# A change to a kernel

A Trainium2 kernel in Tile for eight cores. Each change is traced through the code before it is run; then its result is given, and at the end why.

## The inputs

From the reference program:

~~~python
D_MODEL = 1024
BATCH = 1
SEQ = 256
DEPTH = 1
W_MIX = 1024
N_BRANCH = 3
W_A = W_MIX
H_A = 4
DH_A = W_A // H_A
MLSTM_CHUNK = 64
QK_CONV = 4
W_B = W_MIX
CONF_K = 31
W_C = W_MIX
H_C = 8
DH_C = W_C // H_C
G_C = 2
HPG_C = H_C // G_C
KV_W = G_C * DH_C
CMP_LEN = 32
CMP_STRIDE = 16
CMP_HIDDEN = 256
SLC_LEN = 64
N_SLC = 16
WINDOW = 512
NSA_QBLOCK = 64
NEG = -1e30
IN_SPLITS = (W_A, W_A, W_A, W_A, W_A, H_A, H_A,
             W_B, W_B, W_B,
             W_C, KV_W, KV_W, KV_W, KV_W, KV_W, KV_W, 3 * H_C, W_C,
             N_BRANCH * D_MODEL)
N_IN = sum(IN_SPLITS)
F_GATE_OFFSET = 5 * W_A + H_A
kernel_name = 'hybrid_mlstm_conformer_nsa_trunk'
_first_inputs = setup_float32
_narrow_inputs = setup_float32
~~~

The reference program's inputs, by name, type and shape, before any split over the cores:

~~~text
x: bfloat16 [1, 256, 1024]
c: bfloat16 [1, 1024]
w_ada: bfloat16 [1, 1024, 3072]
b_ada: bfloat16 [1, 3072]
norm_pre: bfloat16 [1, 1024]
norm_post: bfloat16 [1, 1024]
w_in: bfloat16 [1, 1024, 14880]
b_in: bfloat16 [1, 14880]
mlstm_conv_w: bfloat16 [1, 4, 2048]
mlstm_conv_b: bfloat16 [1, 2048]
mlstm_norm: bfloat16 [1, 1024]
conf_dw_w: bfloat16 [1, 31, 1024]
conf_dw_b: bfloat16 [1, 1024]
conf_ln_g: bfloat16 [1, 1024]
conf_ln_b: bfloat16 [1, 1024]
nsa_cmp_pe: bfloat16 [1, 2, 32, 128]
nsa_cmp_w1: bfloat16 [1, 2, 4096, 256]
nsa_cmp_w2: bfloat16 [1, 2, 256, 128]
w_branch: bfloat16 [1, 3, 1024, 1024]
w_out: bfloat16 [1, 1024, 1024]
~~~

## The kernel

This version passes the check below. Lines that stand in the diff are not repeated here, as marked.

~~~python
import ml_dtypes
import numpy as np
import concourse.bass as bass
from concourse import mybir
BF = mybir.dt.bfloat16
F32 = mybir.dt.float32
OP = mybir.AluOpType
ACT = mybir.ActivationFunctionType
AX = mybir.AxisListType
GROUP = [list(range(8))]
AQ, AK, AV, AO, AZ, AI = 0, 1024, 2048, 3072, 4096, 5120
BA, BB, BZ = 5128, 6152, 7176
CQ, CKC, CKS, CG, CZ, MG = 8200, 9224, 9736, 10760, 10784, 11808
def input_shard_spec():
    eight = ("core_a", "core_b", "hbm")
    return {
        "w_ada": (None, None, eight),
        "b_ada": (None, eight),
        "w_branch": (None, None, None, eight),
        "w_out": (None, None, eight),
    }
def kernel(tc, ins, outs):
    nc = tc.nc
    ds = bass.ds
    pe, dve, act, pool, sp = nc.tensor, nc.vector, nc.scalar, nc.gpsimd, nc.sync
    import contextlib
    stack = contextlib.ExitStack()
    cst = stack.enter_context(tc.sbuf_pool(name="cst", bufs=1))
    psp = stack.enter_context(tc.psum_pool(name="psp", bufs=8))
    def sb(shape, dt, name):
# ... lines 31 to 36 stand in the diff
    gg = pid // 4
    dq = pid % 4
    w_in = ins["w_in"][0]
    b_in = ins["b_in"][0]
    wk = w_in.rearrange("(k p) n -> p k n", p=128)
    DEP = mybir.DependencyInfo(mybir.DependencyClass.Sync, mybir.DependencyReason.DATA)
    bulk = []
    def load(dst, src, eng=None):
        d = (eng or sp).dma_start(out=dst, in_=src)
        if len(bulk) >= 3:
            tc.add_manual_dep(d.ins, bulk[-3].ins.name, DEP, reason="pace")
        bulk.append(d)
    pp = np.arange(128)[:, None]
    cc = np.arange(384)[None, :]
    n15 = np.arange(15)[None, :]
    tb_bf = np.concatenate([np.eye(128), np.where(cc - 128 <= pp, 0.0, -1e30),
                            pp <= np.arange(128)[None, :], 16 * n15 + 31 <= pp, 16 * n15 + 31 <= pp + 128], 1)
# ... lines 54 to 87 stand in the diff
    MT = sb([128, 8, 256], BF, "MT")
    OSQ = sb([128, 8, 2], F32, "OSQ")
    FIN = sb([128, 2, 1024], BF, "FIN")
    shared = [ada, KV, partg, UST, YA, YB, YC, MT, OSQ, FIN]
    coll = stack.enter_context(tc.collective(replica_groups=GROUP, shared_outs=[t[:] for t in shared], sems=len(shared)))
# ... lines 93 to 100 stand in the diff
    def rows(i, n, src, eng=pool):
        eng.dma_start(out=srow[i:i + n, :], in_=src)
    def brows(lo, n, off, cols):
        return b_in[lo:lo + 1024 * n].rearrange("(j m) -> j m", m=1024)[:, ds(off, cols)]
    cw = ins["mlstm_conv_w"][0]
    cb = ins["mlstm_conv_b"][0]
    rows(33, 31, ins["conf_dw_w"][0][:, ds(pid * 128, 128)])
    rows(17, 16, cw.rearrange("t (j m) -> (t j) m", m=1024)[:, ds(hh * 256, 256)].rearrange("j (a b) -> j a b", b=128))
# ... lines 109 to 173 stand in the diff
        return colh[:, i:i + 1]
    def cq_(i):
# ... lines 176 to 187 stand in the diff
    dve.scalar_tensor_tensor(s1[:], adaf[:, 8:16], 1.0, gpre, OP.add, OP.mult)
    hT = hTp[:, :, 4:260]
    for kk in range(8):
        src = tps_[kk // 4][:, kk % 4].rearrange("p t n -> p (t n)")
        if kk % 2 == 0:
# ... lines 193 to 208 stand in the diff
    w1 = sb([128, 8, 256], BF, "w1")
    w1v = ins["nsa_cmp_w1"][0].rearrange("j (l4 li d) h -> j li d l4 h", li=4, d=128)
    load(w1[:], w1v[ds(gg, 1), ds(dq, 1)].rearrange("j li d l4 h -> (j li d) l4 h"))
    w_ak = wload("w_ak", hh * 256 + AK, 256)
    w_aq = wload("w_aq", hh * 256 + AQ, 256)
    sp.dma_start(out=brow[0:1, BR_V:BR_V + 768].rearrange("p (j m) -> p j m", m=256), in_=brows(AV, 3, hh * 256, 256).unsqueeze(0))
    w_cq = wload("w_cq", pid * 128 + CQ, 128)
    w_av = wload("w_av", hh * 256 + AV, 256)
    selall = sb([32, 30], BF, "selall")
    sp.dma_start(out=selall[:], in_=selm[:, :])
    w2 = sb([128, 2, 2, 128], BF, "w2")
    load(w2[:].rearrange("p j a d -> p (j a) d"), ins["nsa_cmp_w2"][0].rearrange("j (a p) d -> p (j a) d", p=128))
    w_bz = wload("w_bz", pid * 128 + BZ, 128)
    w_ao = wload("w_ao", hh * 256 + AO, 256)
    sp.dma_start(out=brow[0:1, BR_N:BR_N + 256], in_=ins["mlstm_norm"][0:1, ds(hh * 256, 256)])
    w_az = wload("w_az", hh * 256 + AZ, 256)
    w_cz = wload("w_cz", pid * 128 + CZ, 128)
    w_mg = [wload(f"w_mg{b}", pid * 128 + MG + 1024 * b, 128) for b in range(3)]
    w_br = [sb([128, 8, 128], BF, f"w_br{b}") for b in range(3)]
    for b in (1, 0, 2):
        wsrc = ins["w_branch"][0, b]
        if b == 0:
            load(w_br[b][:].rearrange("p (h e) n -> p h e n", e=2), wsrc.rearrange("(h p e) n -> p h e n", h=4, e=2))
        else:
            load(w_br[b][:], wsrc.rearrange("(p k) n -> p k n", k=8))
    sp.dma_start(out=brow[0:1, BR_P:BR_P + 128], in_=ins["norm_post"][0:1, ds(pid * 128, 128)])
    xs = sb([128, 2, 128], BF, "xs")
    sp.dma_start(out=xs[:], in_=xr[:, :, ds(pid * 128, 128)])
    w_o = sb([128, 8, 128], BF, "w_o")
    load(w_o[:], ins["w_out"][0].rearrange("(p k) n -> p k n", k=8))
# ... lines 239 to 252 stand in the diff
    def hall(k):
# ... lines 254 to 284 stand in the diff
        for c in range(2):
            dve.tensor_copy(XL[:, 4 * c:4 * c + 4, 15 * g:15 * g + 15].rearrange("p l n -> p n l"),
                            cpb[:, g, 4 * c:4 * c + 60].rearrange("p (n l) -> p n l", l=4))
    sg = ps([128, 2, 32])
    for t in range(2):
# ... lines 290 to 295 stand in the diff
    gf = sb([128, 2, 1], F32, "gf")
    gc = sb([128, 2, 3], F32, "gc")
    dve.tensor_copy(gi[:], sgs[:, :, ds(hh, 1)])
    dve.tensor_copy(gf[:], sgs[:, :, ds(hh + 4, 1)])
    dve.tensor_copy(gc[:], sgs[:, :, ds(pid * 3 + 8, 3)])
    gfa = sb([128, 2], F32, "gfa")
    gf2 = gf[:].rearrange("p a b -> p (a b)")
    gi2 = gi[:].rearrange("p a b -> p (a b)")
    dve.scalar_tensor_tensor(gfa[:], gf2, -1.0, gf2, OP.mult, OP.max)
    gfe = sb([128, 2], F32, "gfe")
    act.activation(gfe[:], gfa[:], ACT.Exp, scale=-1.0)
    gfl = sb([128, 2], F32, "gfl")
    act.activation(gfl[:], gfe[:], ACT.Ln, bias=1.0)
    lf = sb([128, 2], F32, "lf")
# ... lines 310 to 342 stand in the diff
    pe.matmul(B_ps[:, 1:2], lhsT=ones_f[:], rhs=lf[:, 0:1], start=False, stop=True)
    Bs = sb([128, 2], F32, "Bs")
    dve.tensor_copy(Bs[:], B_ps[:])
    ga = sb([128, 2], F32, "ga")
# ... lines 347 to 369 stand in the diff
        dve.tensor_scalar(R[:, k, :], identf, ga[:, k:k + 1], None, OP.mult)
    A_ps = ps([128, 256])
    for k in range(2):
        pe.matmul(A_ps[:, 128 * k:128 * k + 128], lhsT=ones_f[:], rhs=R[:, k, :], start=True, stop=False)
        pe.matmul(A_ps[:, 128 * k:128 * k + 128], lhsT=ident, rhs=own_neg[:, 128 * k:128 * k + 128], start=False, stop=True)
    Mx = sb([128, 1], F32, "Mx")
    dve.reduce_max(Mx[:], A_ps[:], axis=AX.X)
    negM = sb([128, 1], F32, "negM")
    dve.tensor_scalar(negM[:], Mx[:], 0.0, -1.0, OP.max, OP.mult)
    Dm = sb([128, 256], F32, "Dm")
# ... lines 380 to 400 stand in the diff
    dve.tensor_copy(KVo[:, 2:4, :], KVv[:, 2:4, ds(gg, 1), :].rearrange("p t g n -> p t (g n)"))
    sums = sb([128, 2, 3], F32, "sums")
    nmx = sb([128, 2, 3], F32, "nmx")
    pbig = {}
    for a in range(2):
        sps = ps([128, 384])
        for t in range(2):
            o = 128 * t
            n = 128 * (t + 1)
            pe.matmul(sps[:, o:o + n], lhsT=cqs[:, 128 * t:128 * t + 128], rhs=KVo[:, 2 * a, 0:n], start=True, stop=False)
            pe.matmul(sps[:, o + n - 128:o + n], lhsT=ident, rhs=cneg, start=False, stop=True)
            dve.reduce_max(nmx[:, t, 1 + a:2 + a], sps[:, o:o + n], axis=AX.X, negate=True)
            p = sb([128, 256], BF, f"pb{a}{t}")
# ... lines 414 to 435 stand in the diff
            for q in range(4):
                pe.matmul(hid_ps[:, j, m, :], lhsT=partg[:, 4 * j + q, 128 * m:128 * m + 128], rhs=sel[:],
                          start=(q == 0), stop=(q == 3))
    hx = hid_ps[:].rearrange("p j m n -> p (j m n)")
    h2 = sb([128, 60], F32, "h2")
    act.activation(h2[:], hx, ACT.Square)
    dve.tensor_scalar(h2[:], h2[:], 0.044715, 1.0, OP.mult, OP.add)
    dve.tensor_tensor(h2[:], h2[:], hx, OP.mult)
    ht = sb([128, 60], F32, "ht")
    act.activation(ht[:], h2[:], ACT.Tanh, scale=0.7978845608028654)
    hid = sb([128, 2, 2, 15], BF, "hid")
    dve.scalar_tensor_tensor(hid[:].rearrange("p j m n -> p (j m n)"), ht[:], 1.0, hx, OP.add, OP.mult)
    kcp = ps([128, 15])
    for m in range(2):
        pe.matmul(kcp[:], lhsT=w2[:, 0, m, :], rhs=hid[:, 0, m, :], start=(m == 0), stop=(m == 1))
    kcT = sb([128, 15], BF, "kcT")
    act.mul(kcT[:], kcp[:], 0.5)
# ... lines 453 to 469 stand in the diff
    dve.tensor_tensor(pce[:], pce[:], cm01, OP.mult)
    dve.tensor_reduce(sums[:, :, 0:1], pce[:], axis=AX.X, op=OP.add)
    ptp = ps([128, 2, 128], BF)
    for k in range(2):
# ... lines 474 to 485 stand in the diff
    dn = sb([128, 1], F32, "dn")
    dve.tensor_scalar(dn[:], num[:, 256:257], -1.0, emt[:], OP.mult, OP.max)
    dve.tensor_tensor(dn[:], num[:, 256:257], dn[:], OP.max)
    rinv = sb([128, 1], F32, "rinv")
    dve.reciprocal(rinv[:], dn[:])
    bst = sb([128, 6], F32, "bst")
    dve.bn_stats(bst[:], num[:, 0:256])
    mv = sb([128, 2], F32, "mv")
    dve.bn_aggr(mv[:], bst[:])
    vv = sb([128, 1], F32, "vv")
    dve.scalar_tensor_tensor(vv[:], rinv[:], rinv[:], mv[:, 1:2], OP.mult, OP.mult)
    dve.tensor_scalar(vv[:], vv[:], 1e-5, None, OP.add)
    pool.tensor_tensor(vv[:], vv[:], mhalf[:, 0:1], OP.pow)
    sr = sb([128, 1], F32, "sr")
# ... lines 500 to 538 stand in the diff
    dve.scalar_tensor_tensor(fac[:], gct[:], 1.0, sums[:], OP.add, OP.mult)
    oT = ps([128, 256])
    for t in range(2):
        dve.tensor_scalar(pc[:, t, 0:15], pce[:, t, :], fac[:, t, 0:1], None, OP.mult)
        n = 128 * (t + 1)
        for a in range(2):
            dve.tensor_scalar(pbig[a, t][:, 0:n], pbig[a, t][:, 0:n], fac[:, t, 1 + a:2 + a], None, OP.mult)
        nb = 2 * (t + 1) + 1
        tpp = ps([128, 5, 128], BF)
        srcs = []
        for a in range(2):
            for b in range(t + 1):
                srcs.append((pbig[a, t][:, 128 * b:128 * b + 128], vt[:, 2 * a + b, :]))
        srcs.append((pc[:, t, :], vc[:]))
        for i, (s, _) in enumerate(srcs):
            pe.transpose(tpp[:, i, :], s, ident)
        tps = sb([128, 5, 128], BF, f"tps{t}")
        if t == 0:
            act.copy(tps[:, 0:nb, :], tpp[:, 0:nb, :])
        else:
# ... lines 559 to 585 stand in the diff
    for e in range(2):
        pe.transpose(yap[:, e, :], ya[:, e:256:2], ident)
    yaT = sb([128, 256], BF, "yaT")
    act.copy(yaT[:], yap[:].rearrange("p e n -> p (e n)"))
    bcast(YA[:], yaT[:])
    czp = ps([128, 256])
    proj_T(czp[:], w_cz, 0, 128, hall)
    tcz = sb([128, 256], F32, "tcz")
    act.activation(tcz[:], czp[:], ACT.Tanh, bias=ch_(8), scale=0.5)
    czb = sb([128, 256], F32, "czb")
    act.activation(czb[:], czp[:], ACT.Identity, bias=cq_(8), scale=0.25)
    Gc = sb([128, 256], F32, "Gc")
    dve.scalar_tensor_tensor(Gc[:], tcz[:], 1.0, czb[:], OP.add, OP.mult)
    yc = sb([128, 256], BF, "yc")
    dve.tensor_tensor(yc[:], oT[:], Gc[:], OP.mult)
    bcast(YC[:], yc[:], **CH8)
    sgm = []
    for b in range(3):
        mp = ps([128, 256])
        proj_T(mp[:], w_mg[b], 0, 128, hall)
        tm = sb([128, 256], F32, f"tm{b}")
        act.activation(tm[:], mp[:], ACT.Tanh, bias=ch_(9 + b), scale=0.5)
        s = sb([128, 256], F32, f"sgm{b}")
        pool.tensor_scalar(s[:], tm[:], 0.5, 0.5, OP.mult, OP.add)
        sgm.append(s)
    gcol = sb([128, 1], F32, "gcol")
    dve.tensor_copy(gcol[:], adaf[:, ds(pid + 16, 1)])
    gdiag = sb([128, 128], F32, "gdiag")
    pool.tensor_scalar(gdiag[:], identf, gcol[:], None, OP.mult)
    gps = ps([128, 2, 128])
    pe.matmul(gps[:, 0, :], lhsT=ones_f[:], rhs=gdiag[:], start=True, stop=True)
    pe.matmul(gps[:, 1, :], lhsT=ones[:], rhs=brow[:, BR_P:BR_P + 128], start=True, stop=True)
    gnp0 = sb([128, 128], F32, "gnp0")
    act.copy(gnp0[:], gps[:, 0, :])
    gnp = sb([128, 128], F32, "gnp")
    dve.tensor_tensor(gnp[:], gnp0[:], gps[:, 1, :], OP.mult)
    def brhs(b, k):
        if b == 0:
            h, e = k // 2, k % 2
            return YA[:, 2 * h:2 * h + 2, 128 * e:128 * e + 128]
        return (YB if b == 1 else YC)[:, k, :]
    mt = [sb([128, 256], F32, f"mt{b}") for b in range(3)]
    for b in (1, 0, 2):
        bp = ps([128, 256])
        for k in range(8):
            pe.matmul(bp[:], lhsT=w_br[b][:, k, :], rhs=brhs(b, k), start=(k == 0), stop=(k == 7))
        dve.tensor_tensor(mt[b][:], bp[:], sgm[b][:], OP.mult)
    m01 = sb([128, 256], F32, "m01")
    pool.tensor_tensor(m01[:], mt[0][:], mt[1][:], OP.add)
    mg = sb([128, 256], BF, "mgd")
    dve.tensor_tensor(mg[:], m01[:], mt[2][:], OP.add)
    bcast(MT[:], mg[:], **CH8)
    ops = ps([128, 2, 128])
    for t in range(2):
        for k in range(8):
            pe.matmul(ops[:, t, :], lhsT=MT[:, k, 128 * t:128 * t + 128], rhs=w_o[:, k, :], start=(k == 0), stop=(k == 7))
    osq = sb([128, 2], F32, "osq")
    oj = sb([128, 2, 128], F32, "oj")
    for t in range(2):
        act.activation(oj[:, t, :], ops[:, t, :], ACT.Square, accum_out=osq[:, t:t + 1])
    bcast(OSQ[:], osq[:])
    og = sb([128, 2, 128], F32, "og")
    for t in range(2):
        dve.tensor_tensor(og[:, t, :], ops[:, t, :], gnp[:], OP.mult)
    orr = sb([128, 2], F32, "orr")
    dve.tensor_reduce(orr[:], OSQ[:].rearrange("p r t -> p t r"), axis=AX.X, op=OP.add)
    dve.tensor_scalar(orr[:], orr[:], 1.0 / 1024, 1e-6, OP.mult, OP.add)
    pool.tensor_tensor(orr[:], orr[:], mhalf[:, 0:2], OP.pow)
    fin = sb([128, 2, 128], BF, "fin")
    for t in range(2):
        dve.scalar_tensor_tensor(fin[:, t, :], og[:, t, :], orr[:, t:t + 1], xs[:, t, :], OP.mult, OP.add)
    bcast(FIN[:], fin[:], "R p t c -> S p t (R c)")
    sp.dma_start(out=outs[0][0].rearrange("(t p) f -> p t f", p=128), in_=FIN[:])
    stack.close()
~~~

## The check

Each version is built for the chip and then run in the instruction-level simulator with its race detector on. The run must end, and the outputs must be finite and agree with the reference within bounds. A version can fail by a data race, a semaphore race, a deadlock, NaN or inf, wrong values, a read of memory that it has not written, or a refusal by the build. The simulator fills memory that was never written with NaN and refuses most reads of bytes that still belong to an earlier tile. Tile gives a tile its slot at its first write; tiles of one tag take their slots in the order in which the code first writes them, while other ready work may be reordered; a deadlock over slots is found when the kernel is built.

## Change 1, to the kernel above

~~~diff
--- before.py
+++ after.py
@@ -31,6 +31,7 @@
         return cst.tile(shape, dt, name=name)
     def ps(shape, dt=F32):
         return psp.tile(shape, dt, name="ps", tag="ps")
+    stack.enter_context(tc.manual_schedule())
     pid = nc.partition_id()
     hh = pid // 2
     qh = pid % 2
@@ -54,34 +55,55 @@
     tb_bf = nc.inline_tensor(tb_bf.astype(ml_dtypes.bfloat16), name="tb_bf")
     selm = np.concatenate([np.eye(30), np.ones((1, 30)), np.zeros((1, 30))], 0)
     selm = nc.inline_tensor(selm.astype(ml_dtypes.bfloat16), name="selm")
-    sm1 = sb([19, 128], BF, "sm1")
+    smc = sb([8, 128], BF, "smc")
+    sm1 = sb([11, 128], BF, "sm1")
     tbf = sb([128, 670], BF, "tbf")
     x_sb = sb([128, 2, 1024], BF, "x_sb")
     wada = sb([128, 8, 384], BF, "wada")
     xr = ins["x"][0].rearrange("(t p) d -> p t d", p=128)
     wadak = ins["w_ada"][0].rearrange("(k p) n -> p k n", p=128)
-    sp.dma_start(out=sm1[0:8, :], in_=ins["c"][0].rearrange("(a b) -> a b", b=128))
+    sp.dma_start(out=smc[:], in_=ins["c"][0].rearrange("(a b) -> a b", b=128))
     act.dma_start(out=tbf[:, 0:128], in_=tb_bf[:, 0:128])
-    load(wada[:, 0:4, :], wadak[:, 0:4, :])
-    pool.dma_start(out=sm1[8:16, :], in_=ins["norm_pre"][0].rearrange("(a b) -> a b", b=128))
-    pool.dma_start(out=sm1[16:19, :], in_=ins["b_ada"][0].rearrange("(a b) -> a b", b=128))
-    load(wada[:, 4:8, :], wadak[:, 4:8, :])
+    sp.dma_start(out=wada[:, 0:4, :], in_=wadak[:, 0:4, :])
     act.dma_start(out=x_sb[:, 0, :], in_=xr[:, 0, :])
-    act.dma_start(out=x_sb[:, 1, :], in_=xr[:, 1, :])
+    sp.dma_start(out=x_sb[:, 1, :], in_=xr[:, 1, :])
+    sp.dma_start(out=wada[:, 4:8, :], in_=wadak[:, 4:8, :])
+    pool.dma_start(out=sm1[0:8, :], in_=ins["norm_pre"][0].rearrange("(a b) -> a b", b=128))
+    pool.dma_start(out=sm1[8:11, :], in_=ins["b_ada"][0].rearrange("(a b) -> a b", b=128))
+    ident = tbf[:, 0:128]
+    band = tbf[:, 128:512]
+    cneg = tbf[:, 256:384]
+    cm01 = tbf[:, 640:670].rearrange("p (t n) -> p t n", t=2)
     ones = sb([128, 128], BF, "ones")
     dve.memset(ones[:], 1.0)
     brow = sb([128, 1312], BF, "brow")
-    dve.memset(brow[:], 0.0)
     ones_f = sb([128, 128], F32, "ones_f")
     dve.memset(ones_f[:], 1.0)
     mhalf = sb([128, 4], F32, "mhalf")
     dve.memset(mhalf[:], -0.5)
     hTp = sb([128, 8, 260], BF, "hTp")
     dve.memset(hTp[:, :, 0:4], 0.0)
+    dve.memset(brow[:], 0.0)
+    halo = sb([128, 2], F32, "halo")
+    dve.memset(halo[:, 0:1], 0.0)
+    dve.memset(halo[:, 1:2], 1.0)
+    XL = sb([128, 8, 32], BF, "XL")
+    dve.memset(XL[:, :, 31:32], 0.0)
+    apad = sb([128, 286], BF, "apad")
+    dve.memset(apad[:, 0:30], 0.0)
+    kpre = [sb([128, 260], BF, f"kpre{a}") for a in range(2)]
+    for a in range(2):
+        dve.memset(kpre[a][:, 0:4], 0.0)
+    V = sb([128, 2, 257], BF, "V")
+    dve.memset(V[:, :, 256:257], 1.0)
+    vc = sb([128, 128], BF, "vc")
+    dve.memset(vc[:], 0.0)
+    pc = sb([128, 2, 128], BF, "pc")
+    dve.memset(pc[:], 0.0)
     ada = sb([128, 8, 3], F32, "ada")
     KV = sb([128, 8, 256], BF, "KV")
     partg = sb([32, 8, 256], BF, "partg")
-    UST = sb([128, 8, 4], F32, "UST")
+    UST = sb([128, 2, 8, 6], F32, "UST")
     YA = sb([128, 8, 256], BF, "YA")
     YB = sb([128, 8, 256], BF, "YB")
     YC = sb([128, 8, 256], BF, "YC")
@@ -93,8 +115,9 @@
     free_sems = list(coll.sems)
     def bcast(dst, src, pattern="R p f -> S p R f", **kw):
         recv = free_sems.pop(0)
-        inc = coll.remote_dma_broadcast_einops(dst, src, remote_sem=recv, repeat=pattern, **kw)
-        coll.wait_inc(recv, inc, acquire=[dst])
+        send = coll.remote_dma_broadcast_einops(dst, src, remote_sem=recv, repeat=pattern, **kw)
+        coll.wait_inc(recv, 16, acquire=[dst])
+        return send
     CH8 = dict(pattern="R (a k) t -> S (R a) k t", sizes={"k": 8})
     NR = 76
     srow = sb([NR, 128], BF, "srow")
@@ -109,65 +132,65 @@
     rows(12, 1, b_in[ds(pid * 128 + CKS, 128)].unsqueeze(0))
     rows(4, 4, brows(BA, 4, pid * 128, 128))
     rows(0, 4, brows(AQ, 2, hh * 256, 256).rearrange("j (a b) -> j a b", b=128), act)
+    rows(64, 1, ins["conf_ln_g"][0:1, ds(pid * 128, 128)], sp)
+    rows(65, 1, ins["conf_ln_b"][0:1, ds(pid * 128, 128)], sp)
+    rows(8, 4, brows(CZ, 4, pid * 128, 128), sp)
+    w_sm = sb([128, 8, 32], BF, "w_sm")
+    sp.dma_start(out=w_sm[:, :, 0:8], in_=wk[:, :, AI:AI + 8])
+    sp.dma_start(out=w_sm[:, :, 8:32], in_=wk[:, :, CG:CG + 24])
+    warm = ps([128, 128])
+    for i in range(38):
+        pe.matmul(warm[:], lhsT=ones[:], rhs=ones[:], start=True, stop=True)
+    dummy = sb([128, 1], F32, "dummy")
+    act.activation(dummy[:], mhalf[:, 0:1], ACT.Tanh)
+    pt = ps([128, 8], BF)
+    pe.transpose(pt[:], smc[:], tbf[0:8, 0:8])
+    cT = sb([128, 8], BF, "cT")
+    dve.tensor_copy(cT[:], pt[:])
+    ada_ps = ps([128, 3])
+    pts = ps([128, 11], BF)
+    pe.transpose(pts[:], sm1[:], tbf[0:11, 0:11])
+    gb = sb([128, 11], F32, "gb")
+    dve.tensor_copy(gb[:], pts[:])
+    gpre, bada = gb[:, 0:8], gb[:, 8:11]
+    ssq = sb([128, 3], F32, "ssq")
+    junk = sb([128, 1024], BF, "junk")
+    junk2 = sb([128, 1024], BF, "junk2")
+    rs = sb([128, 2], F32, "rs")
+    xn = sb([128, 2, 1024], BF, "xn")
+    act.activation(junk[:], x_sb[:, 0, :], ACT.Square, accum_out=ssq[:, 0:1])
+    dve.tensor_scalar(rs[:, 0:1], ssq[:, 0:1], 1.0 / 1024, 1e-6, OP.mult, OP.add)
+    pool.tensor_tensor(rs[:, 0:1], rs[:, 0:1], mhalf[:, 0:1], OP.pow)
+    act.activation(junk[:, 0:512], x_sb[:, 1, 0:512], ACT.Square, accum_out=ssq[:, 1:2])
+    dve.scalar_tensor_tensor(junk2[:, 0:512], x_sb[:, 1, 512:1024], 1.0, x_sb[:, 1, 512:1024], OP.mult, OP.mult, accum_out=ssq[:, 2:3])
     rows(66, 2, b_in[ds(gg * 256 + CKC, 256)].rearrange("(a b) -> a b", b=128), act)
     rows(68, 8, ins["nsa_cmp_pe"][0].rearrange("j (a b) d -> j a b d", b=4)[ds(gg, 1), :, ds(dq, 1), :].rearrange("j a b d -> (j a) (b d)"), act)
     rows(13, 4, cb.rearrange("(j m) -> j m", m=1024)[:, ds(hh * 256, 256)].rearrange("j (a b) -> j a b", b=128), act)
-    rows(64, 1, ins["conf_ln_g"][0:1, ds(pid * 128, 128)], sp)
-    rows(65, 1, ins["conf_ln_b"][0:1, ds(pid * 128, 128)], sp)
-    rows(8, 4, brows(CZ, 4, pid * 128, 128), sp)
-    def wload(name, col, n, eng=sp):
-        t = sb([128, 8, n], BF, name)
-        load(t[:], wk[:, :, ds(col, n)], eng)
-        return t
-    w_kv = wload("w_kv", pid * 128 + CKS, 128)
-    act.dma_start(out=tbf[:, 128:670], in_=tb_bf[:, 128:670])
-    w_bb = wload("w_bb", pid * 128 + BB, 128)
-    ident = tbf[:, 0:128]
-    band = tbf[:, 128:512]
-    cneg = tbf[:, 256:384]
-    cm01 = tbf[:, 640:670].rearrange("p (t n) -> p t n", t=2)
-    warm = ps([128, 128])
-    for i in range(20):
-        pe.matmul(warm[:], lhsT=ones[:], rhs=ones[:], start=True, stop=True)
-    pt = ps([128, 19], BF)
-    pe.transpose(pt[:], sm1[:], tbf[0:19, 0:19])
-    cT = sb([128, 8], BF, "cT")
-    dve.tensor_copy(cT[:], pt[:, 0:8])
-    gb = sb([128, 11], F32, "gb")
-    dve.tensor_copy(gb[:], pt[:, 8:19])
-    gpre, bada = gb[:, 0:8], gb[:, 8:11]
-    ada_ps = ps([128, 3])
+    dve.tensor_scalar(xn[:, 0, :], x_sb[:, 0, :], rs[:, 0:1], None, OP.mult)
     for j in range(3):
         for k in range(8):
             pe.matmul(ada_ps[:, j:j + 1], lhsT=wada[:, k, 128 * j:128 * j + 128], rhs=cT[:, k:k + 1],
                       start=(k == 0), stop=(k == 7))
+    dve.tensor_scalar(rs[:, 1:2], ssq[:, 1:2], ssq[:, 2:3], 1.0 / 1024, OP.add, OP.mult)
+    dve.tensor_scalar(rs[:, 1:2], rs[:, 1:2], 1e-6, None, OP.add)
     ada_s = sb([128, 3], F32, "ada_s")
-    ssq = sb([128, 2], F32, "ssq")
-    junk = sb([128, 1024], BF, "junk")
-    junk2 = sb([128, 1024], BF, "junk2")
-    act.activation(junk[:], x_sb[:, 0, :], ACT.Square, accum_out=ssq[:, 0:1])
-    dve.scalar_tensor_tensor(junk2[:], x_sb[:, 1, :], 1.0, x_sb[:, 1, :], OP.mult, OP.mult, accum_out=ssq[:, 1:2])
-    rs = sb([128, 2], F32, "rs")
-    dve.tensor_scalar(rs[:], ssq[:], 1.0 / 1024, 1e-6, OP.mult, OP.add)
-    pool.tensor_tensor(rs[:], rs[:], mhalf[:, 0:2], OP.pow)
-    dve.tensor_tensor(ada_s[:], ada_ps[:], bada, OP.add)
+    ada_add = dve.tensor_tensor(ada_s[:], ada_ps[:], bada, OP.add)
     bcast(ada[:], ada_s[:])
-    xn = sb([128, 2, 1024], BF, "xn")
-    for t in range(2):
-        dve.tensor_scalar(xn[:, t, :], x_sb[:, t, :], rs[:, t:t + 1], None, OP.mult)
-    tps_ = []
-    for k4 in range(2):
-        tp = ps([128, 4, 2, 128], BF)
-        for k in range(4):
-            for t in range(2):
-                pe.transpose(tp[:, k, t, :], xn[:, t, 128 * (4 * k4 + k):128 * (4 * k4 + k) + 128], ident)
-        tps_.append(tp)
+    pool.tensor_tensor(rs[:, 1:2], rs[:, 1:2], mhalf[:, 0:1], OP.pow)
+    dve.tensor_scalar(xn[:, 1, :], x_sb[:, 1, :], rs[:, 1:2], None, OP.mult)
+    tps_ = [ps([128, 4, 2, 128], BF) for k4 in range(2)]
     bt = ps([128, NR], BF)
-    pe.transpose(bt[:], srow[:], tbf[0:NR, 0:NR])
+    for t in range(2):
+        for kk in range(8):
+            pe.transpose(tps_[kk // 4][:, kk % 4, t, :], xn[:, t, 128 * kk:128 * kk + 128], ident)
+        if t == 0:
+            pe.transpose(bt[:], srow[:], tbf[0:NR, 0:NR])
     col = sb([128, NR], F32, "col")
+    colh = sb([128, NR], F32, "colh")
+    colq = sb([128, NR], F32, "colq")
     dve.tensor_copy(col[:], bt[:])
-    colh = sb([128, NR], F32, "colh")
     dve.tensor_scalar(colh[:], col[:], 0.5, None, OP.mult)
+    dve.tensor_scalar(colq[:], col[:], 0.25, None, OP.mult)
     def cc_(i):
         return col[:, i:i + 1]
     def ch_(i):
@@ -176,12 +199,25 @@
         return colq[:, i:i + 1]
     ddw = sb([128, 31, 128], BF, "ddw")
     dqk = sb([128, 16, 128], BF, "dqk")
-    for i in range(12):
-        dve.tensor_scalar(ddw[:, i, :], ident, ch_(33 + i), None, OP.mult)
-    for i in range(12, 20):
-        act.activation(ddw[:, i, :], ident, ACT.Copy, scale=ch_(33 + i))
-    for i in (2, 6, 10, 14, 3, 7, 11):
-        pool.tensor_scalar(dqk[:, i, :], ident, cc_(17 + i), None, OP.mult)
+    def dd(i, eng):
+        if eng is act:
+            act.activation(ddw[:, i, :], ident, ACT.Copy, scale=ch_(33 + i))
+        else:
+            eng.tensor_scalar(ddw[:, i, :], ident, ch_(33 + i), None, OP.mult)
+    def dk(i, eng):
+        if eng is act:
+            act.activation(dqk[:, i, :], ident, ACT.Copy, scale=cc_(17 + i))
+        else:
+            eng.tensor_scalar(dqk[:, i, :], ident, cc_(17 + i), None, OP.mult)
+    colb = sb([128, 8], BF, "colb")
+    dve.tensor_copy(colb[:], col[:, 68:76])
+    dve.tensor_copy(XL[:, :, 30:31], colb[:].unsqueeze(2))
+    for i in range(0, 4):
+        dd(i, act)
+    for i in range(4, 8):
+        dd(i, dve)
+    for i in range(8, 12):
+        dd(i, pool)
     adaf = ada[:].rearrange("p a b -> p (a b)")
     shift = adaf[:, 0:8]
     s1 = sb([128, 8], F32, "s1")
@@ -193,16 +229,18 @@
             act.activation(hT[:, kk, :], src, ACT.Identity, bias=shift[:, kk:kk + 1], scale=s1[:, kk:kk + 1])
         else:
             dve.tensor_scalar(hT[:, kk, :], src, s1[:, kk:kk + 1], shift[:, kk:kk + 1], OP.mult, OP.add)
-    for i in range(20, 31):
-        dve.tensor_scalar(ddw[:, i, :], ident, ch_(33 + i), None, OP.mult)
-    def brow_load(off, n, src):
-        act.dma_start(out=brow[0:1, off:off + n], in_=src)
+    def wload(name, col, n, eng=sp):
+        t = sb([128, 8, n], BF, name)
+        load(t[:], wk[:, :, ds(col, n)], eng)
+        return t
+    w_kv = sb([128, 8, 128], BF, "w_kv")
+    bulk.append(sp.dma_start(out=w_kv[:], in_=wk[:, :, ds(pid * 128 + CKS, 128)]))
+    tc.add_manual_dep(bulk[0].ins, ada_add.ins.name, DEP, reason="behind the ada exchange")
+    w_bb = wload("w_bb", pid * 128 + BB, 128)
+    w_ba = wload("w_ba", pid * 128 + BA, 128)
+    sp.dma_start(out=tbf[:, 128:670], in_=tb_bf[:, 128:670])
     BR_S, BR_V, BR_O, BR_Z, BR_N, BR_D, BR_P = 0, 32, 288, 544, 800, 1056, 1184
-    w_ba = wload("w_ba", pid * 128 + BA, 128)
     w_cmp = wload("w_cmp", gg * 256 + CKC, 256)
-    w_sm = sb([128, 8, 32], BF, "w_sm")
-    sp.dma_start(out=w_sm[:, :, 0:8], in_=wk[:, :, AI:AI + 8])
-    load(w_sm[:, :, 8:32], wk[:, :, CG:CG + 24])
     sp.dma_start(out=brow[0:1, BR_D:BR_D + 128], in_=ins["conf_dw_b"][0:1, ds(pid * 128, 128)])
     sp.dma_start(out=brow[0:1, BR_S:BR_S + 8], in_=b_in[AI:AI + 8].unsqueeze(0))
     sp.dma_start(out=brow[0:1, BR_S + 8:BR_S + 32], in_=b_in[CG:CG + 24].unsqueeze(0))
@@ -239,14 +277,11 @@
     xh = sb([128, 8, 64], BF, "xh")
     hq = sb([128, 8, 132], BF, "hq")
     own_neg = sb([128, 256], BF, "own_neg")
-    halo = sb([128, 2], F32, "halo")
     qhf = sb([128, 1], F32, "qhf")
     sel = sb([32, 15], BF, "sel")
     cmneg = sb([128, 2, 15], F32, "cmneg")
     identf = sb([128, 128], F32, "identf")
     utf = sb([128, 128], F32, "utf")
-    colb = sb([128, 8], BF, "colb")
-    colq = sb([128, NR], F32, "colq")
     def proj_T(out, w, c0, n, rhs):
         for k in range(8):
             pe.matmul(out, lhsT=w[:, k, c0:c0 + n], rhs=rhs(k), start=(k == 0), stop=(k == 7))
@@ -254,31 +289,29 @@
         return hT[:, k, :]
     kvp = ps([128, 256])
     proj_T(kvp[:], w_kv, 0, 128, hall)
+    bbp = ps([128, 256])
+    proj_T(bbp[:], w_bb, 0, 128, hall)
+    bap = ps([128, 256])
+    proj_T(bap[:], w_ba, 0, 128, hall)
     kv_s = sb([128, 256], BF, "kv_s")
     act.activation(kv_s[:], kvp[:], ACT.Identity, bias=cc_(12))
     bcast(KV[:], kv_s[:])
-    bbp = ps([128, 256])
-    proj_T(bbp[:], w_bb, 0, 128, hall)
+    dve.tensor_copy(xh[:], hT.rearrange("p k (c f) -> p k c f", f=4)[:, :, :, ds(dq, 1)].rearrange("p k c f -> p k (c f)"))
+    for i in range(20, 31):
+        dd(i, dve)
+    for i in range(12, 16):
+        dd(i, pool)
     tb = sb([128, 256], F32, "tb")
     act.activation(tb[:], bbp[:], ACT.Tanh, bias=ch_(5), scale=0.5)
-    bap = ps([128, 256])
-    proj_T(bap[:], w_ba, 0, 128, hall)
+    for i in range(16, 20):
+        dd(i, act)
     bab = sb([128, 256], F32, "bab")
     act.activation(bab[:], bap[:], ACT.Identity, bias=cc_(4))
-    apad = sb([128, 286], BF, "apad")
-    dve.memset(apad[:, 0:30], 0.0)
     dve.scalar_tensor_tensor(apad[:, 30:286], tb[:], 1.0, bab[:], OP.add, OP.mult)
-    for i in (15, 0, 4, 8, 12, 1, 5, 9, 13):
-        pool.tensor_scalar(dqk[:, i, :], ident, cc_(17 + i), None, OP.mult)
-    dve.tensor_copy(xh[:], hT.rearrange("p k (c f) -> p k c f", f=4)[:, :, :, ds(dq, 1)].rearrange("p k c f -> p k (c f)"))
-    dve.tensor_copy(colb[:], col[:, 68:76])
     cps = ps([128, 2, 64])
     for g in range(2):
         for k in range(8):
             pe.matmul(cps[:, g, :], lhsT=w_cmp[:, k, 128 * g:128 * g + 128], rhs=xh[:, k, :], start=(k == 0), stop=(k == 7))
-    XL = sb([128, 8, 32], BF, "XL")
-    dve.memset(XL[:, :, 31:32], 0.0)
-    dve.tensor_copy(XL[:, :, 30:31], colb[:].unsqueeze(2))
     cpb = sb([128, 2, 64], BF, "cpb")
     for g in range(2):
         dve.tensor_scalar(cpb[:, g, :], cps[:, g, :], cc_(66 + g), None, OP.add)
@@ -290,6 +323,12 @@
         for k in range(8):
             pe.matmul(sg[:, t, :], lhsT=hT[:, k, 128 * t:128 * t + 128], rhs=w_sm[:, k, :], start=(k == 0), stop=False)
         pe.matmul(sg[:, t, :], lhsT=ones[:], rhs=brow[:, BR_S:BR_S + 32], start=False, stop=True)
+    dve.tensor_copy(identf[:], ident)
+    dve.tensor_copy(utf[:], tbf[:, 512:640])
+    utf = utf[:]
+    identf = identf[:]
+    dve.tensor_copy(own_neg[:], band[:, ds(128 - qh * 128, 256)])
+    dve.tensor_copy(qhf[:], halo[:, ds(qh, 1)])
     sgs = sb([128, 2, 32], F32, "sgs")
     dve.tensor_copy(sgs[:], sg[:])
     gi = sb([128, 2, 1], F32, "gi")
@@ -310,33 +349,36 @@
     dve.scalar_tensor_tensor(lf[:], gf2, 0.0, gfl[:], OP.min, OP.subtract)
     gct = sb([128, 2, 3], F32, "gct")
     act.activation(gct[:], gc[:], ACT.Tanh, scale=0.5)
-    dve.tensor_copy(identf[:], ident)
-    dve.tensor_copy(utf[:], tbf[:, 512:640])
-    utf = utf[:]
-    identf = identf[:]
-    dve.tensor_copy(own_neg[:], band[:, ds(128 - qh * 128, 256)])
-    dve.memset(halo[:, 0:1], 0.0)
-    dve.memset(halo[:, 1:2], 1.0)
-    dve.tensor_copy(qhf[:], halo[:, ds(qh, 1)])
+    u_ps = ps([128, 2, 128])
+    ust = sb([128, 2, 6], F32, "ust")
+    for t in range(2):
+        for i in range(31):
+            pe.matmul(u_ps[:, t, :], lhsT=apad[:, i + 128 * t:i + 128 * t + 128], rhs=ddw[:, i, :], start=(i == 0), stop=False)
+        pe.matmul(u_ps[:, t, :], lhsT=ones[:], rhs=brow[:, BR_D:BR_D + 128], start=False, stop=True)
+        dve.bn_stats(ust[:, t, :], u_ps[:, t, :])
+    bcast(UST[:], ust[:], "R p t c -> S p t R c")
     dve.tensor_copy(hq[:], hTp[:, :, ds(qh * 128, 132)])
-    u_ps = [ps([128, 128]) for t in range(2)]
-    for t in range(2):
-        for i in range(31):
-            pe.matmul(u_ps[t][:], lhsT=apad[:, i + 128 * t:i + 128 * t + 128], rhs=ddw[:, i, :], start=(i == 0), stop=False)
-        pe.matmul(u_ps[t][:], lhsT=ones[:], rhs=brow[:, BR_D:BR_D + 128], start=False, stop=True)
-    ust = sb([128, 4], F32, "ust")
-    u_s = sb([128, 2, 128], F32, "u_s")
-    uj = sb([128, 2, 128], F32, "uj")
-    for t in range(2):
-        act.activation(u_s[:, t, :], u_ps[t][:], ACT.Copy, accum_out=ust[:, t:t + 1])
-        act.activation(uj[:, t, :], u_ps[t][:], ACT.Square, accum_out=ust[:, 2 + t:3 + t])
-    bcast(UST[:], ust[:])
+    for i in (2, 6, 10, 14, 3, 7, 11, 15):
+        dk(i, pool)
     part = ps([32, 256])
     for l4 in range(8):
         pe.matmul(part[:], lhsT=XL[:, l4, :], rhs=w1[:, l4, :], start=(l4 == 0), stop=(l4 == 7))
     part_s = sb([32, 256], BF, "part_s")
     act.copy(part_s[:], part[:])
     bcast(partg[:], part_s[:])
+    def silu2(dst, src, i, tmp_name, shape):
+        th = sb(shape, F32, tmp_name + "t")
+        xb = sb(shape, F32, tmp_name + "x")
+        act.activation(th[:], src, ACT.Tanh, bias=ch_(i), scale=0.5)
+        dve.tensor_scalar(xb[:], src, cc_(i), None, OP.add)
+        dve.scalar_tensor_tensor(dst, th[:], 1.0, xb[:], OP.add, OP.mult)
+    kT = sb([128, 2, 256], BF, "kT")
+    qT = sb([128, 2, 128], BF, "qT")
+    kps, qps = [], []
+    for a in range(2):
+        kp = ps([128, 256])
+        proj_T(kp[:], w_ak, 128 * a, 128, hall)
+        act.activation(kpre[a][:, 4:260], kp[:], ACT.Identity, bias=cc_(2 + a))
     B_ps = ps([128, 2])
     pe.matmul(B_ps[:, 0:1], lhsT=utf, rhs=lf[:, 0:1], start=True, stop=True)
     pe.matmul(B_ps[:, 1:2], lhsT=utf, rhs=lf[:, 1:2], start=True, stop=False)
@@ -347,23 +389,19 @@
     dve.tensor_tensor(ga[:], gi2, Bs[:], OP.subtract)
     Bo = sb([128, 1], F32, "Bo")
     dve.tensor_copy(Bo[:], Bs[:, ds(qh, 1)])
-    def silu2(dst, src, i, tmp_name, shape):
-        th = sb(shape, F32, tmp_name + "t")
-        xb = sb(shape, F32, tmp_name + "x")
-        act.activation(th[:], src, ACT.Tanh, bias=ch_(i), scale=0.5)
-        dve.tensor_scalar(xb[:], src, cc_(i), None, OP.add)
-        dve.scalar_tensor_tensor(dst, th[:], 1.0, xb[:], OP.add, OP.mult)
-    kT = sb([128, 2, 256], BF, "kT")
-    qT = sb([128, 2, 128], BF, "qT")
-    for a in range(2):
-        kp = ps([128, 256])
-        proj_T(kp[:], w_ak, 128 * a, 128, hall)
-        kpre = sb([128, 260], BF, f"kpre{a}")
-        dve.memset(kpre[:, 0:4], 0.0)
-        act.activation(kpre[:, 4:260], kp[:], ACT.Identity, bias=cc_(2 + a))
+    for i in (0, 4, 8, 12, 1, 5, 9, 13):
+        dk(i, dve)
+    qpre = []
+    for a in range(2):
+        qp = ps([128, 132])
+        proj_T(qp[:], w_aq, 128 * a, 128, lambda k: hq[:, k, :])
+        qpre.append(sb([128, 132], BF, f"qpre{a}"))
+        act.activation(qpre[a][:], qp[:], ACT.Identity, bias=cc_(a))
+        dve.tensor_scalar(qpre[a][:, 0:4], qpre[a][:, 0:4], qhf[:], None, OP.mult)
+    for a in range(2):
         kc = ps([128, 256])
         for t in range(4):
-            pe.matmul(kc[:], lhsT=dqk[:, 4 * t + 2 + a, :], rhs=kpre[:, 1 + t:257 + t], start=(t == 0), stop=(t == 3))
+            pe.matmul(kc[:], lhsT=dqk[:, 4 * t + 2 + a, :], rhs=kpre[a][:, 1 + t:257 + t], start=(t == 0), stop=(t == 3))
         silu2(kT[:, a, :], kc[:], 15 + a, f"ks{a}", [128, 256])
     R = sb([128, 2, 128], F32, "R")
     for k in range(2):
@@ -380,21 +418,22 @@
     act.activation(Dm[:], A_ps[:], ACT.Exp, bias=negM[:])
     emt = sb([128, 1], F32, "emt")
     act.activation(emt[:], Bo[:], ACT.Exp, bias=negM[:], scale=-1.0)
-    for a in range(2):
-        qp = ps([128, 132])
-        proj_T(qp[:], w_aq, 128 * a, 128, lambda k: hq[:, k, :])
-        qpre = sb([128, 132], BF, f"qpre{a}")
-        act.activation(qpre[:], qp[:], ACT.Identity, bias=cc_(a))
-        dve.tensor_scalar(qpre[:, 0:4], qpre[:, 0:4], qhf[:], None, OP.mult)
-        qc = ps([128, 128])
-        for t in range(4):
-            pe.matmul(qc[:], lhsT=dqk[:, 4 * t + a, :], rhs=qpre[:, 1 + t:129 + t], start=(t == 0), stop=(t == 3))
-        silu2(qT[:, a, :], qc[:], 13 + a, f"qs{a}", [128, 128])
     SC = 128 ** -0.5
     cqp = ps([128, 256])
     proj_T(cqp[:], w_cq, 0, 128, hall)
     cqs = sb([128, 256], BF, "cqs")
     dve.tensor_scalar(cqs[:], cqp[:], cc_(7), SC, OP.add, OP.mult)
+    for a in range(2):
+        qc = ps([128, 128])
+        for t in range(4):
+            pe.matmul(qc[:], lhsT=dqk[:, 4 * t + a, :], rhs=qpre[a][:, 1 + t:129 + t], start=(t == 0), stop=(t == 3))
+        silu2(qT[:, a, :], qc[:], 13 + a, f"qs{a}", [128, 128])
+    for t in range(2):
+        vp = ps([128, 256])
+        for k in range(8):
+            pe.matmul(vp[:], lhsT=hT[:, k, 128 * t:128 * t + 128], rhs=w_av[:, k, :], start=(k == 0), stop=False)
+        pe.matmul(vp[:], lhsT=ones[:], rhs=brow[:, BR_V:BR_V + 256], start=False, stop=True)
+        act.copy(V[:, t, 0:256], vp[:])
     KVo = sb([128, 4, 256], BF, "KVo")
     KVv = KV[:].rearrange("p (t g) n -> p t g n", g=2)
     dve.tensor_copy(KVo[:, 0:2, :], KVv[:, 0:2, ds(gg, 1), :].rearrange("p t g n -> p t (g n)"))
@@ -414,22 +453,43 @@
             act.activation(p[:, 0:n], sps[:, o:o + n], ACT.Exp, bias=nmx[:, t, 1 + a:2 + a],
                            accum_out=sums[:, t, 1 + a:2 + a])
             pbig[a, t] = p
-    V = sb([128, 2, 257], BF, "V")
-    dve.memset(V[:, :, 256:257], 1.0)
-    for t in range(2):
-        vp = ps([128, 256])
-        for k in range(8):
-            pe.matmul(vp[:], lhsT=hT[:, k, 128 * t:128 * t + 128], rhs=w_av[:, k, :], start=(k == 0), stop=False)
-        pe.matmul(vp[:], lhsT=ones[:], rhs=brow[:, BR_V:BR_V + 256], start=False, stop=True)
-        act.copy(V[:, t, 0:256], vp[:])
     S_ps = ps([128, 256])
     for a in range(2):
         pe.matmul(S_ps[:], lhsT=qT[:, a, :], rhs=kT[:, a, :], start=(a == 0), stop=(a == 1))
     Pm = sb([128, 256], BF, "Pm")
     dve.scalar_tensor_tensor(Pm[:], S_ps[:], 1.0 / 64, Dm[:], OP.mult, OP.mult)
+    bzp = ps([128, 256])
+    proj_T(bzp[:], w_bz, 0, 128, hall)
+    tbz = sb([128, 256], F32, "tbz")
+    act.activation(tbz[:], bzp[:], ACT.Tanh, bias=ch_(6), scale=0.5)
+    bzb = sb([128, 256], F32, "bzb")
+    act.activation(bzb[:], bzp[:], ACT.Identity, bias=cc_(6))
+    Gb = sb([128, 256], F32, "Gb")
+    dve.scalar_tensor_tensor(Gb[:], tbz[:], 1.0, bzb[:], OP.add, OP.mult)
+    umv = sb([128, 2, 2], F32, "umv")
+    for t in range(2):
+        dve.bn_aggr(umv[:, t, :], UST[:, t, :, :])
+    uv = sb([128, 2], F32, "uv")
+    dve.tensor_scalar(uv[:].unsqueeze(2), umv[:, :, 1:2], 0.0, 1e-5, OP.max, OP.add)
+    pool.tensor_tensor(uv[:], uv[:], mhalf[:, 0:2], OP.pow)
+    un = sb([128, 2, 128], BF, "un")
+    for t in range(2):
+        dve.tensor_scalar(un[:, t, :], u_ps[:, t, :], umv[:, t, 0:1], uv[:, t:t + 1], OP.subtract, OP.mult)
+    unp = ps([128, 2, 128], BF)
+    for t in range(2):
+        pe.transpose(unp[:, t, :], un[:, t, :], ident)
+    unf = unp[:].rearrange("p t n -> p (t n)")
+    tl = sb([128, 256], F32, "tl")
+    act.activation(tl[:], unf, ACT.Tanh, bias=ch_(65), scale=ch_(64))
+    zl = sb([128, 256], F32, "zl")
+    dve.tensor_scalar(zl[:], unf, cq_(64), cq_(65), OP.mult, OP.add)
+    yl = sb([128, 256], F32, "yl")
+    dve.scalar_tensor_tensor(yl[:], tl[:], 1.0, zl[:], OP.add, OP.mult)
+    yb = sb([128, 256], BF, "yb")
+    dve.tensor_tensor(yb[:], yl[:], Gb[:], OP.mult)
+    bcast(YB[:], yb[:], **CH8)
     dve.tensor_copy(sel[:], selall[:, ds(gg * 15, 15)])
     dve.tensor_scalar(cmneg[:], cm01, 1.0, 1e30, OP.subtract, OP.mult)
-    dve.tensor_scalar(colq[:], col[:], 0.25, None, OP.mult)
     hid_ps = ps([128, 2, 2, 15])
     for j in range(2):
         for m in range(2):
@@ -453,17 +513,19 @@
     vcp = ps([15, 128])
     for m in range(2):
         pe.matmul(vcp[:], lhsT=hid[:, 1, m, :], rhs=w2[:, 1, m, :], start=(m == 0), stop=(m == 1))
-    vc = sb([128, 128], BF, "vc")
-    dve.memset(vc[:], 0.0)
     act.mul(vc[0:15, :], vcp[:], 0.5)
+    vtp = ps([128, 4, 128], BF)
+    for a in range(2):
+        for t in range(2):
+            pe.transpose(vtp[:, 2 * a + t, :], KVo[:, 1 + 2 * a, 128 * t:128 * t + 128], ident)
+    vt = sb([128, 4, 128], BF, "vt")
+    dve.tensor_copy(vt[:], vtp[:])
     scp = ps([128, 2, 15])
     for t in range(2):
         pe.matmul(scp[:, t, :], lhsT=cqs[:, 128 * t:128 * t + 128], rhs=kcT[:], start=True, stop=True)
     scm = sb([128, 2, 15], F32, "scm")
     dve.tensor_tensor(scm[:], scp[:], cmneg[:], OP.add)
     dve.tensor_reduce(nmx[:, :, 0:1], scm[:], axis=AX.X, op=OP.max, negate=True)
-    pc = sb([128, 2, 128], BF, "pc")
-    dve.memset(pc[:], 0.0)
     pce = sb([128, 2, 15], F32, "pce")
     for t in range(2):
         act.activation(pce[:, t, :], scm[:, t, :], ACT.Exp, bias=nmx[:, t, 0:1])
@@ -474,12 +536,6 @@
         pe.transpose(ptp[:, k, :], Pm[:, 128 * k:128 * k + 128], ident)
     PT = sb([128, 2, 128], BF, "PT")
     dve.tensor_copy(PT[:], ptp[:])
-    vtp = ps([128, 4, 128], BF)
-    for a in range(2):
-        for t in range(2):
-            pe.transpose(vtp[:, 2 * a + t, :], KVo[:, 1 + 2 * a, 128 * t:128 * t + 128], ident)
-    vt = sb([128, 4, 128], BF, "vt")
-    dve.tensor_copy(vt[:], vtp[:])
     num = ps([128, 257])
     for k in range(2):
         pe.matmul(num[:], lhsT=PT[:, k, :], rhs=V[:, k, :], start=(k == 0), stop=(k == 1))
@@ -500,39 +556,27 @@
     dve.tensor_tensor(sr[:], vv[:], rinv[:], OP.mult)
     yn = sb([128, 256], F32, "yn")
     dve.tensor_scalar(yn[:], num[:, 0:256], mv[:, 0:1], sr[:], OP.subtract, OP.mult)
-    usum = sb([128, 4], F32, "usum")
-    dve.tensor_reduce(usum[:], UST[:].rearrange("p r c -> p c r"), axis=AX.X, op=OP.add)
-    dve.tensor_scalar(usum[:], usum[:], 1.0 / 1024, None, OP.mult)
-    um2 = sb([128, 2], F32, "um2")
-    dve.tensor_tensor(um2[:], usum[:, 0:2], usum[:, 0:2], OP.mult)
-    uv = sb([128, 2], F32, "uv")
-    dve.tensor_tensor(uv[:], usum[:, 2:4], um2[:], OP.subtract)
-    dve.tensor_scalar(uv[:], uv[:], 0.0, 1e-5, OP.max, OP.add)
-    pool.tensor_tensor(uv[:], uv[:], mhalf[:, 0:2], OP.pow)
-    un = sb([128, 2, 128], BF, "un")
-    for t in range(2):
-        dve.tensor_scalar(un[:, t, :], u_s[:, t, :], usum[:, t:t + 1], uv[:, t:t + 1], OP.subtract, OP.mult)
-    bzp = ps([128, 256])
-    proj_T(bzp[:], w_bz, 0, 128, hall)
-    tbz = sb([128, 256], F32, "tbz")
-    act.activation(tbz[:], bzp[:], ACT.Tanh, bias=ch_(6), scale=0.5)
-    bzb = sb([128, 256], F32, "bzb")
-    act.activation(bzb[:], bzp[:], ACT.Identity, bias=cc_(6))
-    Gb = sb([128, 256], F32, "Gb")
-    dve.scalar_tensor_tensor(Gb[:], tbz[:], 1.0, bzb[:], OP.add, OP.mult)
-    unp = ps([128, 2, 128], BF)
-    for t in range(2):
-        pe.transpose(unp[:, t, :], un[:, t, :], ident)
-    unf = unp[:].rearrange("p t n -> p (t n)")
-    tl = sb([128, 256], F32, "tl")
-    act.activation(tl[:], unf, ACT.Tanh, bias=ch_(65), scale=ch_(64))
-    zl = sb([128, 256], F32, "zl")
-    dve.tensor_scalar(zl[:], unf, cq_(64), cq_(65), OP.mult, OP.add)
-    yl = sb([128, 256], F32, "yl")
-    dve.scalar_tensor_tensor(yl[:], tl[:], 1.0, zl[:], OP.add, OP.mult)
-    yb = sb([128, 256], BF, "yb")
-    dve.tensor_tensor(yb[:], yl[:], Gb[:], OP.mult)
-    bcast(YB[:], yb[:], **CH8)
+    def ptok(w, br):
+        p = ps([128, 256])
+        for k in range(8):
+            pe.matmul(p[:], lhsT=hq[:, k, 4:132], rhs=w[:, k, :], start=(k == 0), stop=False)
+        pe.matmul(p[:], lhsT=ones[:], rhs=brow[:, br:br + 256], start=False, stop=True)
+        return p
+    op_ = ptok(w_ao, BR_O)
+    to = sb([128, 256], F32, "to")
+    act.activation(to[:], op_[:], ACT.Tanh, scale=0.5)
+    zp_ = ptok(w_az, BR_Z)
+    tz = sb([128, 256], F32, "tz")
+    act.activation(tz[:], zp_[:], ACT.Tanh, scale=0.5)
+    zq = sb([128, 256], F32, "zq")
+    act.activation(zq[:], zp_[:], ACT.Copy, scale=0.25)
+    nrm = ps([128, 256])
+    pe.matmul(nrm[:], lhsT=ones[:], rhs=brow[:, BR_N:BR_N + 256], start=True, stop=True)
+    Gm = sb([128, 256], F32, "Gm")
+    G1 = sb([128, 256], F32, "G1")
+    dve.scalar_tensor_tensor(G1[:], to[:], 1.0, nrm[:], OP.add, OP.mult)
+    dve.scalar_tensor_tensor(Gm[:], tz[:], 1.0, zq[:], OP.add, OP.mult)
+    pool.tensor_tensor(Gm[:], Gm[:], G1[:], OP.mult)
     dve.tensor_scalar(sums[:], sums[:], 1e-30, None, OP.max)
     dve.reciprocal(sums[:], sums[:])
     fac = sb([128, 2, 3], F32, "fac")
@@ -559,27 +603,6 @@
             dve.tensor_copy(tps[:, 0:nb, :], tpp[:, 0:nb, :])
         for i, (_, v) in enumerate(srcs):
             pe.matmul(oT[:, 128 * t:128 * t + 128], lhsT=v, rhs=tps[:, i, :], start=(i == 0), stop=(i == nb - 1))
-    def ptok(w, br):
-        p = ps([128, 256])
-        for k in range(8):
-            pe.matmul(p[:], lhsT=hq[:, k, 4:132], rhs=w[:, k, :], start=(k == 0), stop=False)
-        pe.matmul(p[:], lhsT=ones[:], rhs=brow[:, br:br + 256], start=False, stop=True)
-        return p
-    op_ = ptok(w_ao, BR_O)
-    to = sb([128, 256], F32, "to")
-    act.activation(to[:], op_[:], ACT.Tanh, scale=0.5)
-    zp_ = ptok(w_az, BR_Z)
-    tz = sb([128, 256], F32, "tz")
-    act.activation(tz[:], zp_[:], ACT.Tanh, scale=0.5)
-    zq = sb([128, 256], F32, "zq")
-    act.activation(zq[:], zp_[:], ACT.Copy, scale=0.25)
-    nrm = ps([128, 256])
-    pe.matmul(nrm[:], lhsT=ones[:], rhs=brow[:, BR_N:BR_N + 256], start=True, stop=True)
-    Gm = sb([128, 256], F32, "Gm")
-    G1 = sb([128, 256], F32, "G1")
-    dve.scalar_tensor_tensor(G1[:], to[:], 1.0, nrm[:], OP.add, OP.mult)
-    dve.scalar_tensor_tensor(Gm[:], tz[:], 1.0, zq[:], OP.add, OP.mult)
-    pool.tensor_tensor(Gm[:], Gm[:], G1[:], OP.mult)
     ya = sb([128, 256], BF, "ya")
     dve.tensor_tensor(ya[:], yn[:], Gm[:], OP.mult)
     yap = ps([128, 2, 128], BF)
~~~

### Trace

1. The diff in order.
   - `tc.manual_schedule()` is entered.
   - `sm1` splits into `smc` [8,128] and `sm1` [11,128]. The early loads leave the paced `load`.
   - Memsets of `halo`, `XL`, `apad`, `kpre`, `V`, `vc`, `pc` move to the front, and `UST` becomes [128,2,8,6].
   - `bcast` waits for 16 in place of the returned `inc`.
   - `warm` runs 38 matmuls, `ssq` gets three columns, and the transposes run t-major.
   - The `ddw`/`dqk` builds move over three engines.
   - `w_kv` gets a dependency on `ada_add`.
   - `u_ps` becomes one tile, kept in PSUM until `un`. Its statistics use `bn_stats`/`bn_aggr`.
   - The k, q, V, YB and `ptok` blocks move.

2. Order under the manual schedule. Can each engine following the code's order make a cycle? Each moved consumer must follow its producer in the text. `wload` is now defined before `w_bb`, its first use. `brow_load` has no printed caller, and `brows(AV, 3, ...)` fills 768 columns from `BR_V`=32, which covers V, O and Z. `identf`, `utf` and `own_neg` are filled before `R`, `B_ps` and `A_ps` read them. The code order is a valid serial order, so data waits alone make no cycle.

3. Startup bytes. `pe.transpose(pt[:], smc[:], tbf[0:8, 0:8])` gives [128,8] and `pts` gives [128,11]. The latter has an odd count: the Trainium skill (PSUM) says that a 2-byte transpose zeroes the half-word after the last element. Here that is column 11, bytes 22 to 23 of a bank-padded tile, and only columns 0 to 10 are read. `gb[:, 0:8]` is `norm_pre` and `gb[:, 8:11]` is `b_ada`, matching rows 0:8 and 8:11 of the new `sm1`.

4. `srow` before `bt`. The rows are 0-3, 4-7, 8-11, 12, 13-16, 17-32, 33-63, 64, 65, 66-67 and 68-75, which is 76 in all. The last three `act` DMAs stand before `pe.transpose(bt[:], srow[:], ...)`, so nothing unwritten is read.

5. Norm statistics. `ssq[:, 0:1]` covers all of token tile 0. For tile 1, `act` sums columns 0:512 into column 1 and `dve` sums 512:1024 into column 2. `(ssq1 + ssq2) * 1/1024` and then `+1e-6` equals the old formula. `junk[:, 0:512]` is rewritten by the same engine and never read. `ada_ps` is [128,3], and each column closes its group before the next starts, so a `start` that clears the bank's bits harms no open group.

6. Transposes t-major. At t=0 the eight transposes write both `tps_` tiles, then `bt`, then t=1. All overwrite, none accumulates, and `hT` reads after all of them.

7. Conv weights. `ddw`: 0-3 act, 4-7 dve, 8-11 pool, 20-30 dve, 12-15 pool, 16-19 act, which is all 31, before `u_ps`. `dqk`: pool 2,6,10,14,3,7,11,15 and dve 0,4,8,12,1,5,9,13, which is all 16. `kc` at a=0 uses 2,6,10,14 and `qc` at a=1 uses 1,5,9,13, and both stand after their builds. GpSimd touches only SBUF in these.

8. `tbf[:, 128:670]` now loads on `sp` behind `w_bb` and `w_ba`. Readers: `utf` 512:640, `band`, `cneg`, `cm01`. The first read follows `sg`, after the load in the text. Earlier readers use columns 0:128 only.

9. `bulk[0]` and `ada_add`. The early loads no longer append, so `bulk` is empty until `w_kv`, and `bulk[0]` is `w_kv`. The argument order matches `load`: the later instruction first, then the name of the earlier. `ada_add` needs `wada`, issued on `sp` ahead of `w_kv`. No cycle.

10. `u_ps`, one bank of 1 KiB used. For t=0: 31 matmuls plus the bias, closed by `stop=True`, then `bn_stats` reads columns 0:128. For t=1, `start` clears bits over the bank but not data, so t=0's values stay for `un`. Could DVE's read at t=0 collide with PE's write at t=1? They share one tensor and bank, and Tile serializes two engines on one bank within a tensor. Closed.

11. Slots while `u_ps` is held. First writes after it: `part`, `kp`×2, `B_ps`, `qp`×2, `kc`×2, `A_ps`, `cqp`, `qc`×2, `vp`×2, `sps`×2, `S_ps`, `bzp`. Does holding one slot out of 8 block them? With strict rotation the eighth successor, the second `kc`, would want `u_ps`'s slot, while `un` stands behind that `kc`'s DVE work. Slots come from a free pool, however. In code order each of these tiles has its last reader soon after its write, so about three or four are live beside `u_ps`. At startup `warm`, `pt`, `pts`, `ada_ps`, two `tps_` and `bt` are seven, and `kvp` makes eight with the earlier ones already read out. Late, `oT` is live with `tpp`, `yap`, `czp`. Never more than 8.

12. Layer-norm values. `bn_stats` gives 6 numbers per token tile over 128 channels. `"R p t c -> S p t R c"` fills [128,2,8,6], and the source [128,2,6] matches p, t, c. `bn_aggr(umv[:, t, :], UST[:, t, :, :])` combines eight equal-sized records into mean and variance over 1024 channels, the quantities that `usum` and `um2` formed before. `uv` is clamped, given 1e-5 and raised to -0.5. `un` reads one PSUM tensor with fp32 pointer scalars, which is legal on VectorE.

13. The wait of 16. Old: `inc = coll.remote_dma_broadcast_einops(...)`, then `wait_inc(recv, inc, ...)`. New: a fixed 16. Is the full count 16? Each broadcast pops its own semaphore, so no two share one, and there are ten shared tiles for ten calls: ada, KV, UST, partg, YB, YA, YC, MT, OSQ, FIN. The Trainium skill (DMA) says only the full count means that all the data has landed. It gives 16 as the full increment of one DMA, but does not say what eight peers add to one receiver under this call. The value of `inc` is not printed. A total of 16 over eight senders is two each, which is consistent with sixteen engines divided over eight destinations. A larger `inc` would let readers start early. No printed line shows a mismatch.

14. Remaining moves. `XL` column 30 comes from `colb`, 31 from the memset and 0 to 29 from `cpb`, before `part`. `colq` is filled before `cq_(64)`. `kpre[a][:, 0:4]` is zeroed and 4:260 written before `kc`. `hq` is copied before `qp` and `ptok`. `vt` precedes the `oT` loop. `Gm` precedes `ya`.

15. Weighing. No missing writer, illegal operand or cycle was found. The riskiest new access is the read of a received tile after `wait_inc(recv, 16, ...)`, closed only if 16 is the full count. The next is `u_ps` held long, closed by the free pool and the low live count. The forecast is a pass, with the count of 16 as the main doubt.

Verdict before the run: it passes the check (chance of passing: 75 in 100).

### Result

The version passed the check.

## Why change 1 passed

A near version produced NaN or inf:

~~~text
concourse.bass_interp.WorkerFailure: Worker process crashed during simulation: 1 (exit code 1), 2 (exit code 1), 6 (exit code 1)
Worker 1 raised bass_rust.NonfiniteError: ps_269 has 16384 nan elements, 50%
(The other workers' errors are in this exception's `raised`, and on stderr.)
~~~

From that version to this one:

~~~diff
--- before.py
+++ after.py
@@ -178,4 +178,5 @@
     bcast(ada[:], ada_s[:])
     pool.tensor_tensor(rs[:, 1:2], rs[:, 1:2], mhalf[:, 0:1], OP.pow)
+    dve.tensor_scalar(xn[:, 1, :], x_sb[:, 1, :], rs[:, 1:2], None, OP.mult)
     tps_ = [ps([128, 4, 2, 128], BF) for k4 in range(2)]
     bt = ps([128, NR], BF)
@@ -188,5 +189,4 @@
     colh = sb([128, NR], F32, "colh")
     colq = sb([128, NR], F32, "colq")
-    dve.tensor_scalar(xn[:, 1, :], x_sb[:, 1, :], rs[:, 1:2], None, OP.mult)
     dve.tensor_copy(col[:], bt[:])
     dve.tensor_scalar(colh[:], col[:], 0.5, None, OP.mult)
~~~

The version passes because `xn[:, 1, :]` is written before the transposes that read it. The line `dve.tensor_scalar(xn[:, 1, :], x_sb[:, 1, :], rs[:, 1:2], None, OP.mult)` stands ahead of the loop whose t=1 trips run `pe.transpose(tps_[kk // 4][:, kk % 4, t, :], xn[:, t, ...], ident)`. Tile derives read-after-write waits from the order in which the code writes the accesses, so TensorE waits for this multiply.

In the near version that one line stands after `colq` is allocated, below the transposes. No earlier write of `xn[:, 1, :]` exists, so the t=1 transposes had nothing to wait for. They read memory that the simulator had filled with NaN, and the late multiply was only a write behind a read.

The message fits: 16384 elements at 50% means 32768 in all, a [128, 256] read, with NaN in 128 × 128 of it. That is one token half, as when `src`, the view of a `tps_` tile, holds NaN for token tile 1. Likely `ps_269` is one of the two `tps_` tiles; the message does not name it. The deciding rule, a write traced before its read, comes from Tile's dependency tracking and the check's NaN fill. What a chip would produce there was not run.

The trace in hindsight. The forecast was right. The deciding place, though, lies in step 6, which counts the eight transposes per t and the later readers of the PSUM tiles but never asks who writes `xn[:, 1, :]` before t=1. Step 5 follows the sums for tile 1 and stops before that multiply. Step 2's general "The code order is a valid serial order" covers it without a test.

Step 13 left its count as "which is consistent". It is settled: each of eight senders in a push adds 2 to the receiver's semaphore, 16 in all, and the wait guards later accesses of the acquired buffer. Step 11 rested on slots coming from a free pool; the pass shows that the build found no slot deadlock.

To carry over. When a change splits a per-tile computation and reorders it around the loop that consumes it, find for each slice the write that stands before its first read in the code, because Tile orders a read only behind writes already traced.
